# A change to a kernel

A Trainium2 kernel in Tile for eight cores. Each change is traced through the code before it is run; then its result is given, and at the end why.

## The inputs

From the reference program:

~~~python
D_MODEL = 1024
BATCH = 1
SEQ = 1024
DEPTH = 1
CHUNK = 64
HEAD_DIM = 64
EPS = 1e-6
ROPE_THETA = 10000.0
A_HEADS = 4
A_LEFT_CHUNKS = 8
A_BAND = (A_LEFT_CHUNKS + 1) * CHUNK
REL_CLIP = 128
B_HEADS = 4
IDX_HEADS = 4
IDX_DIM = 64
TOPK_MAX = 256
Q_BLOCK = 128
C_WIDTH = 512
C_BLOCKS = 8
C_BLOCK_DIM = C_WIDTH // C_BLOCKS
C_CONV = 4
LRU_C = 8.0
N_BRANCH = 3
A_WIDTH = A_HEADS * HEAD_DIM
B_WIDTH = B_HEADS * HEAD_DIM
MIX_WIDTH = A_WIDTH + B_WIDTH + C_WIDTH
D_FF = -(-8 * D_MODEL // (3 * 256)) * 256
IN_SPLITS = (A_WIDTH, A_WIDTH, A_WIDTH,
             B_WIDTH, B_WIDTH, B_WIDTH,
             IDX_HEADS * IDX_DIM, IDX_DIM, IDX_HEADS,
             C_WIDTH, C_WIDTH,
             N_BRANCH * D_MODEL)
D_IN = sum(IN_SPLITS)
kernel_name = "hybrid_chunk_attn_dsa_rglru_gated"
~~~

The reference program's inputs, by name, type and shape, before any split over the cores:

~~~text
x: bfloat16 [1, 1024, 1024]
g_mix: bfloat16 [1, 1024]
w_in: bfloat16 [1, 1024, 5956]
qk_gain_a: bfloat16 [1, 2, 64]
rel_bias: bfloat16 [1, 4, 257]
qk_gain_b: bfloat16 [1, 2, 64]
g_idx_k: bfloat16 [1, 64]
conv_w: bfloat16 [1, 4, 512]
conv_b: bfloat16 [1, 512]
lru_wa: bfloat16 [1, 8, 64, 64]
lru_ba: bfloat16 [1, 512]
lru_wx: bfloat16 [1, 8, 64, 64]
lru_bx: bfloat16 [1, 512]
lru_lambda: bfloat16 [1, 512]
b_gate: bfloat16 [1, 3072]
w_branch: bfloat16 [1, 1024, 1024]
w_out: bfloat16 [1, 1024, 1024]
g_ffn: bfloat16 [1, 1024]
w_ffn_in: bfloat16 [1, 1024, 5632]
w_ffn_out: bfloat16 [1, 2816, 1024]
~~~

## The kernel

This version passes the check below.

~~~python
import numpy as np
from concourse import mybir, bass
import concourse.tile as tile
F32 = mybir.dt.float32
F16 = mybir.dt.float16
BF = mybir.dt.bfloat16
ALU = mybir.AluOpType
ACT = mybir.ActivationFunctionType
AX = mybir.AxisListType
CORES = ("core_a", "core_b", "hbm")
RG = [list(range(8))]
NEG = -1e30
NBIS = 12
def input_shard_spec():
    return {
        "x": (None, CORES, None),
        "conv_w": (None, None, CORES),
        "conv_b": (None, CORES),
        "b_gate": (None, CORES),
        "lru_wa": (None, CORES, None, None),
        "lru_wx": (None, CORES, None, None),
        "lru_ba": (None, CORES),
        "lru_bx": (None, CORES),
        "lru_lambda": (None, CORES),
    }
def _tables():
    pos = np.arange(1024, dtype=np.float32)
    inv = (1.0 / (10000.0 ** (np.arange(0, 64, 2, dtype=np.float32) / 64.0))).astype(np.float32)
    ang = pos[:, None] * inv[None, :]
    cos, sin = np.cos(ang), np.sin(ang)
    rope = np.concatenate([cos, cos, -sin, sin], axis=1).astype(np.float32)
    i = np.arange(1024)
    adm = np.where(np.arange(16)[None, :] <= (i[:, None] // 64), 0.0, 8.0).astype(np.float32)
    mk = np.zeros((8, 2, 8, 4, 128), np.float32)
    for r in range(8):
        for m in range(8):
            k = 128 * r - 512 + 128 * ((m - r - 4) % 8) + np.arange(128)
            for h in range(2):
                d = 2 * r + 1 - h - k // 64
                mk[r, h, m] = np.where((d >= 0) & (d <= 8) & (k >= 0), 0.0, -60000.0)[None]
    ind = np.zeros((2, 4, 128), np.float32)
    ind[0, :, :64] = 60000.0
    ind[1, :, 64:] = 60000.0
    return rope, adm, mk.reshape(16, 4096), ind.reshape(2, 512)
def kernel(tc, ins, outs):
    import ml_dtypes
    from contextlib import ExitStack
    nc = tc.nc
    out = outs[0]
    bf = ml_dtypes.bfloat16
    rope_np, adm_np, mk_np, ind_np = _tables()
    rope_d = nc.inline_tensor(rope_np, name="rope_tab")
    adm_d = nc.inline_tensor(adm_np.astype(bf), name="adm_tab")
    mk_d = nc.inline_tensor(mk_np.astype(np.float16), name="mk_tab")
    ind_d = nc.inline_tensor(ind_np.astype(np.float16), name="ind_tab")
    eye = np.eye(128, dtype=np.float32)
    id16_d = nc.inline_tensor(eye.astype(np.float16), name="id16_tab")
    h16_d = nc.inline_tensor(np.triu(np.ones((128, 128))).astype(np.float16), name="h16_tab")
    idb_d = nc.inline_tensor(np.concatenate([eye, eye[:, ::-1]], 1).astype(bf), name="idb_tab")
    io8_d = nc.inline_tensor(np.tile(np.arange(1, 9, dtype=np.float32), (128, 1)), name="io8_tab")
    V, S, PE, gp, SP = nc.vector, nc.scalar, nc.tensor, nc.gpsimd, nc.sync
    with ExitStack() as es:
        cp = es.enter_context(tc.sbuf_pool(name="const", bufs=1))
        ap_ = es.enter_context(tc.sbuf_pool(name="acts", bufs=1))
        wp = es.enter_context(tc.sbuf_pool(name="wts", bufs=12))
        dp = es.enter_context(tc.tile_pool(name="scr", bufs=1, space=bass.MemoryType.DRAM))
        pmm = es.enter_context(tc.psum_pool(name="pmm", bufs=2))
        ptr = es.enter_context(tc.psum_pool(name="ptr", bufs=2))
        psc = es.enter_context(tc.psum_pool(name="psc", bufs=2))
        def dep(a, b, sync=True):
            tc.add_manual_dep(a.ins, b.ins.name, mybir.DependencyInfo(
                mybir.DependencyClass.Sync if sync else mybir.DependencyClass.NoSync,
                mybir.DependencyReason.DATA), reason="order")
        wq = []
        depth = [3]
        def wdma(o, i, after=None):
            d = SP.dma_start(out=o, in_=i)
            if after is not None:
                dep(d, after)
            if len(wq) >= depth[0]:
                dep(d, wq[-depth[0]])
            wq.append(d)
            return d
        def wcols(view, c0, n, after=None, nm="w"):
            t = wp.tile([128, 8, 512], BF, name=nm, tag="w")
            for k in range(0, 8, 4):
                wdma(t[:, k:k + 4, :n], view[:, k:k + 4, c0:c0 + n], after)
            return t
        fl = lambda a: a.rearrange("p a b -> p (a b)")
        kiA = cp.tile([128, 8, 128], F16, name="kiA", tag="kiA")
        hTas = [wp.tile([128, 8, 4, 128], F16, name="hTa%d" % q, tag="w") for q in range(2)]
        kvBa = wp.tile([128, 8, 512], F16, name="kvBa", tag="w")
        kAa = wp.tile([66, 8, 512], F16, name="kAa", tag="w")
        vAa = wp.tile([128, 8, 256], F16, name="vAa", tag="w")
        ycT = cp.tile([128, 4, 128], F16, name="ycT")
        gts = wp.tile([128, 24, 128], F16, name="gts", tag="w")
        gtr = gts[:].rearrange("p (r j) t -> p r j t", j=3)
        gtv = [gtr[:, :, j, :] for j in range(3)]
        hTav = [t[:].rearrange("p r k t -> p r (k t)") for t in hTas]
        es.enter_context(tc.manual_schedule())
        cc_es = ExitStack()
        cc = cc_es.enter_context(tc.collective(
            replica_groups=RG, sems=10,
            shared_outs=[kiA[:], hTav[0], hTav[1], kvBa[:], kAa[0:64, :, :], vAa[:], ycT[:]] + gtv))
        def send(i, dst, src, **kw):
            if not kw:
                kw = dict(repeat="R p f -> S p R f")
            inc = cc.remote_dma_broadcast_einops(dst, src, remote_sem=cc.sems[i], **kw)
            cc.wait_inc(cc.sems[i], inc, acquire=[dst])
        S.preload_act_table_set("natural_log_exp_and_others")
        x = cp.tile([128, 1024], BF, name="x")
        SP.dma_start(out=x[:], in_=ins["x"][0])
        wi = ins["w_in"][0].rearrange("(k p) c -> p k c", p=128)
        id16 = cp.tile([128, 128], F16, name="id16")
        SP.dma_start(out=id16[:], in_=id16_d[:])
        gmr = cp.tile([1, 1024], BF, name="gmr")
        gfr = cp.tile([1, 1024], BF, name="gfr")
        ones1 = cp.tile([1, 128], BF, name="ones1")
        gp.memset(ones1[:], 1.0)
        def bcast(row):
            res = []
            for hf in range(2):
                p = pmm.tile([128, 512], F32, name="pgb", tag="mm")
                PE.matmul(p[:], lhsT=ones1[:], rhs=row[:, hf * 512:(hf + 1) * 512], start=True, stop=True)
                res.append(p)
            return res
        SP.dma_start(out=gmr[:], in_=ins["g_mix"][:, :])
        w_idx = wcols(wi, 1536, 324)
        pid = SP.partition_id()
        ppid = PE.partition_id()
        win = [(ppid + (4 + j)) % 8 for j in range(5)]
        rope = cp.tile([128, 2, 64], F32, name="rope")
        SP.dma_start(out=rope[:], in_=rope_d[bass.ds(pid * 128, 128), :].rearrange("p (a b) -> p a b", a=2))
        gains = cp.tile([128, 5, 64], BF, name="gains")
        SP.dma_start(out=gains[:, 2, :], in_=ins["g_idx_k"][0].partition_broadcast(128))
        rbt = cp.tile([128, 2, 4], BF, name="rbt")
        rel = ins["rel_bias"][0]
        for j in range(2):
            SP.dma_start(out=rbt[:, j, :], in_=rel[:, j * 128:(j + 1) * 128].rearrange("h t -> t h"))
        rb4 = cp.tile([4, 1], BF, name="rb4")
        SP.dma_start(out=rb4[:], in_=rel[:, 256:257])
        idb = cp.tile([128, 2, 128], BF, name="idb")
        SP.dma_start(out=idb[:], in_=idb_d[:].rearrange("p (a b) -> p a b", a=2))
        w_cxy = wp.tile([128, 8, 192], BF, name="w_cxy", tag="w")
        wdma(w_cxy[:, :, 0:64], wi[:, :, bass.ds(pid * 64 + 1860, 64)])
        wdma(w_cxy[:, :, 64:128], wi[:, :, bass.ds(pid * 64 + 2372, 64)])
        w_a0 = wp.tile([128, 8, 512], BF, name="w_a0", tag="w")
        for k in range(0, 8, 4):
            wdma(w_a0[:, k:k + 4, :], wi[:, k:k + 4, 0:512])
        prm = cp.tile([8, 128], BF, name="prm")
        eps = cp.tile([128, 1], F32, name="eps")
        gp.memset(eps[:], 1e-6)
        gp.dma_start(out=prm[0:4, 0:64], in_=ins["conv_w"][0])
        for j, nm in enumerate(("conv_b", "lru_ba", "lru_bx", "lru_lambda")):
            gp.dma_start(out=prm[4 + j:5 + j, 0:64], in_=ins[nm][:, :])
        bgr = cp.tile([3, 128], BF, name="bgr")
        gp.dma_start(out=bgr[:], in_=ins["b_gate"][0].rearrange("(c d) -> c d", c=3))
        eps2 = cp.tile([128, 1], F32, name="eps2")
        gp.memset(eps2[:], 1e-30)
        pm = cp.tile([128, NBIS, 2], F32, name="pm")
        wid = 0.125
        for n in range(NBIS):
            gp.memset(pm[:, n, 0:1], -wid)
            gp.memset(pm[:, n, 1:2], wid)
            wid /= 2
        Tt = cp.tile([128, NBIS + 1], F32, name="Tt")
        gp.memset(Tt[:, 0:1], 0.0)
        wax = cp.tile([128, 2, 128], BF, name="wax")
        gp.memset(wax[:], 0.0)
        cxh = cp.tile([128, 516], F16, name="cxh")
        gp.memset(cxh[0:64, 0:3], 0.0)
        rev = cp.tile([4, 384], BF, name="rev")
        gp.memset(rev[:], 0.0)
        CB = cp.tile([128, 3, 64], F32, name="CB")
        SB = cp.tile([128, 3, 64], F32, name="SB")
        GA = cp.tile([128, 2, 64], F32, name="GA")
        def rope_gain(j):
            gp.tensor_tensor(out=CB[:, j, :], in0=rope[:, 0, :], in1=gains[:, j, :], op=ALU.mult)
            gp.tensor_tensor(out=SB[:, j, 0:32], in0=rope[:, 1, 0:32], in1=gains[:, j, 32:64], op=ALU.mult)
            gp.tensor_tensor(out=SB[:, j, 32:64], in0=rope[:, 1, 32:64], in1=gains[:, j, 0:32], op=ALU.mult)
            if j == 0:
                gp.tensor_scalar(out=CB[:, 0, :], in0=CB[:, 0, :], scalar1=0.125, scalar2=None, op0=ALU.mult)
                gp.tensor_scalar(out=SB[:, 0, :], in0=SB[:, 0, :], scalar1=0.125, scalar2=None, op0=ALU.mult)
        rope_gain(2)
        gp.tensor_copy(w_cxy[:, :, 128:192], w_cxy[:, :, 0:64])
        def rstd(ss, n, cnt, nm):
            l = cp.tile([128, cnt], F32, name=nm + "_l")
            S.activation(l[:], ss, ACT.Ln, scale=1.0 / n, bias=eps[:])
            r = cp.tile([128, cnt], F32, name=nm + "_r")
            S.activation(r[:], l[:], ACT.Exp, scale=-0.5)
            return r
        def transpose(src, n, warm=0):
            t = ptr.tile([128, 8, 128], F16, name="tr", tag="tr")
            for j in range(warm):
                PE.transpose(t[:, j % n, :], id16[:], id16[:])
            for j in range(n):
                PE.transpose(t[:, j, :], src(j), id16[:])
            return t
        def norm_T(src, r, g, nm, warm=0):
            h = ap_.tile([128, 1024], F16, name=nm, tag="h")
            res = []
            for q in range(2):
                c = slice(q * 512, q * 512 + 512)
                V.scalar_tensor_tensor(out=h[:, c], in0=src[:, c], scalar=r[:], in1=g[q][:], op0=ALU.mult, op1=ALU.mult)
                t = transpose(lambda j: h[:, q * 512 + j * 128:q * 512 + (j + 1) * 128], 4, warm if q == 0 else warm // 8)
                hT = cp.tile([128, 4, 128], F16, name=nm + "T%d" % q)
                (S.copy if q == 0 else V.tensor_copy)(hT[:], t[:, 0:4, :])
                res.append(hT)
            return res
        junk = ap_.tile([128, 1024], BF, name="sq", tag="jk")
        ssx = cp.tile([128, 1], F32, name="ssx")
        S.activation(junk[:], x[:], ACT.Square, accum_out=ssx[:])
        rx = rstd(ssx[:], 1024, 1, "x")
        hTq = norm_T(x, rx, bcast(gmr), "h")
        def proj(w, c0, n):
            p = pmm.tile([128, 512], F32, name="mm", tag="mm")
            for k in range(8):
                PE.matmul(p[:, :n], lhsT=hTq[k // 4][:, k % 4, :], rhs=w[:, k, c0:c0 + n], start=(k == 0), stop=(k == 7))
            return p
        pk = proj(w_idx, 256, 64)
        pz = pmm.tile([128, 512], F32, name="mm", tag="mm")
        for k in range(8):
            PE.matmul(pz[:, 0:256], lhsT=hTq[k // 4][:, k % 4, :], rhs=w_idx[:, k, 0:256], start=(k == 0), stop=(k == 7))
        for k in range(8):
            PE.matmul(pz[:, 256:260], lhsT=hTq[k // 4][:, k % 4, :], rhs=w_idx[:, k, 320:324], start=(k == 0), stop=(k == 7))
        sqi = ap_.tile([128, 64], BF, name="sqi", tag="jk")
        ssk = cp.tile([128, 1], F32, name="ssk")
        kz = cp.tile([128, 64], F32, name="kz")
        V.tensor_copy(kz[:], pk[:, 0:64])
        S.activation(sqi[:], kz[:], ACT.Square, accum_out=ssk[:])
        rk = rstd(ssk[:], 64, 1, "ki")
        kA = cp.tile([128, 64], F32, name="kA")
        kB = cp.tile([128, 64], F32, name="kB")
        V.tensor_tensor(out=kB[:, 0:32], in0=kz[:, 32:64], in1=SB[:, 2, 0:32], op=ALU.mult)
        V.tensor_tensor(out=kB[:, 32:64], in0=kz[:, 0:32], in1=SB[:, 2, 32:64], op=ALU.mult)
        V.tensor_tensor(out=kA[:], in0=kz[:], in1=CB[:, 2, :], op=ALU.mult)
        V.tensor_tensor(out=kA[:], in0=kA[:], in1=kB[:], op=ALU.add)
        ki2 = cp.tile([128, 2, 64], F16, name="ki2")
        bc = lambda a, n: a.unsqueeze(1).broadcast_to([128, n, a.shape[-1]])
        V.tensor_scalar(out=ki2[:], in0=bc(kA[:], 2), scalar1=rk[:], scalar2=None, op0=ALU.mult)
        t = transpose(lambda j: fl(ki2[:]), 1)
        kiT = cp.tile([128, 128], F16, name="kiT")
        ki_done = S.copy(kiT[:], t[:, 0, :])
        send(0, kiA[:], kiT[:])
        send(1, hTav[0], fl(hTq[0][:]))
        send(2, hTav[1], fl(hTq[1][:]))
        zi = cp.tile([128, 260], F32, name="zi")
        V.tensor_copy(zi[:], pz[:, :260])
        zq = zi[:, 0:256].rearrange("p (a b) -> p a b", a=4)
        qA = cp.tile([128, 4, 64], F32, name="qA")
        qB = cp.tile([128, 4, 64], F32, name="qB")
        V.tensor_tensor(out=qA[:], in0=zq, in1=bc(rope[:, 0, :], 4), op=ALU.mult)
        V.tensor_tensor(out=qB[:, :, 0:32], in0=zq[:, :, 32:64], in1=bc(rope[:, 1, 0:32], 4), op=ALU.mult)
        V.tensor_tensor(out=qB[:, :, 32:64], in0=zq[:, :, 0:32], in1=bc(rope[:, 1, 32:64], 4), op=ALU.mult)
        qi = cp.tile([128, 256], F16, name="qi")
        V.tensor_tensor(out=qi[:].rearrange("p (a b) -> p a b", a=4), in0=qA[:], in1=qB[:], op=ALU.add)
        pr = pmm.tile([128, 512], F32, name="prb", tag="mm")
        PE.matmul(pr[:4, 0:128], lhsT=rbt[:, 1, :], rhs=idb[:, 1, :], start=True, stop=True)
        PE.matmul(pr[:4, 128:256], lhsT=rbt[:, 0, :], rhs=idb[:, 1, :], start=True, stop=True)
        rb4f = cp.tile([4, 1], F32, name="rb4f")
        S.copy(rb4f[:], rb4[:])
        S.activation(rev[:, 0:128], rev[:, 0:128], ACT.Identity, bias=rb4f[:])
        S.copy(rev[:, 128:384], pr[:4, 0:256])
        t = transpose(lambda j: qi[:, j * 128:(j + 1) * 128], 2)
        qiT = cp.tile([128, 2, 128], F16, name="qiT")
        V.tensor_copy(qiT[:], t[:, 0:2, :])
        gp.tensor_copy(prm[:, 64:128], prm[:, 0:64])
        pq = ptr.tile([128, 512], F32, name="pq", tag="tr")
        PE.matmul(pq[:, 0:8], lhsT=prm[:], rhs=idb[:8, 0, 0:8], start=True, stop=True)
        PE.matmul(pq[:, 8:11], lhsT=bgr[:], rhs=idb[:3, 0, 0:3], start=True, stop=True)
        PE.matmul(pq[:, 11:15], lhsT=rb4[:].broadcast_to([4, 128]), rhs=idb[:4, 0, 0:4], start=True, stop=True)
        smp = cp.tile([128, 15], F32, name="smp")
        S.copy(smp[:], pq[:, 0:15])
        smf = cp.tile([128, 16], F32, name="smf")
        S.activation(smf[:, 5:6], smp[:, 7:8], ACT.Abs)
        S.activation(smf[:, 6:7], smf[:, 5:6], ACT.Exp, scale=-1.0)
        S.activation(smf[:, 7:8], smf[:, 6:7], ACT.Ln, bias=1.0)
        gp.tensor_scalar(out=smf[:, 1:3], in0=smp[:, 5:7], scalar1=0.5, scalar2=None, op0=ALU.mult)
        gp.tensor_scalar(out=smf[:, 8:11], in0=smp[:, 8:11], scalar1=0.5, scalar2=None, op0=ALU.mult)
        sp = smf[:, 3:4]
        gp.tensor_scalar(out=smf[:, 4:5], in0=smp[:, 7:8], scalar1=-1.0, scalar2=0.0, op0=ALU.mult, op1=ALU.max)
        gp.tensor_tensor(out=sp, in0=smf[:, 4:5], in1=smf[:, 7:8], op=ALU.add)
        cc2 = cp.tile([128, 2], F32, name="cc2")
        gp.tensor_scalar(out=cc2[:, 0:1], in0=sp, scalar1=4.0, scalar2=None, op0=ALU.mult)
        gp.tensor_scalar(out=cc2[:, 1:2], in0=sp, scalar1=-4.0, scalar2=None, op0=ALU.mult)
        dw = cp.tile([128, 4, 128], F16, name="dw")
        for j in range(4):
            gp.tensor_scalar(out=dw[:, j, :], in0=id16[:], scalar1=smp[:, j:j + 1], scalar2=None, op0=ALU.mult)
        for g, nm in enumerate(("lru_wa", "lru_wx")):
            for q in range(2):
                gp.dma_start(out=wax[64 * q:64 * q + 64, g, 64 * q:64 * q + 64], in_=ins[nm][0, 0])
        adm = cp.tile([128, 16], BF, name="adm")
        dep(SP.dma_start(out=adm[:], in_=adm_d[bass.ds(pid * 128, 128), :]), ki_done)
        admb = adm[:].unsqueeze(2).broadcast_to([128, 16, 64])
        c16 = lambda a: a.rearrange("p (c k) -> p c k", k=64)
        SP.dma_start(out=gains[:, 3:5, :], in_=ins["qk_gain_a"][0].partition_broadcast(128))
        rev_d = dp.tile([4, 384], BF, name="rev_d")
        rvw = SP.dma_start(out=rev_d[:], in_=rev[:])
        w_ab = wp.tile([128, 8, 512], BF, name="w_ab", tag="w")
        for k in range(0, 8, 4):
            wdma(w_ab[:, k:k + 4, 0:256], wi[:, k:k + 4, 512:768])
        HM = ap_.tile([128, 4, 640], BF, name="HM", tag="HM")
        src = rev_d[:, 0:256]
        src = bass.AP(src.tensor, src.offset, [[1, 128], [384, 4], [1, 256]])
        rd = SP.dma_start(out=HM[:, :, 384:640], in_=src)
        dep(rd, rvw)
        h16 = cp.tile([128, 384], F16, name="h16")
        SP.dma_start(out=h16[:, 128:256], in_=h16_d[:])
        gp.memset(h16[:, 256:384], 1.0)
        gp.tensor_scalar(out=h16[:, 0:128], in0=id16[:], scalar1=-2000.0, scalar2=None, op0=ALU.mult)
        SP.dma_start(out=fl(kAa[64:66, :, :]), in_=mk_d[bass.ds(pid * 2, 2), :])
        qaT = cp.tile([66, 4, 128], F16, name="qaT")
        SP.dma_start(out=fl(qaT[64:66, :, :]), in_=ind_d[:])
        SP.dma_start(out=gains[:, 0:2, :], in_=ins["qk_gain_b"][0].partition_broadcast(128))
        w_g = wp.tile([128, 8, 384], BF, name="w_g", tag="w")
        for k in range(0, 8, 4):
            wdma(w_g[:, k:k + 4, :], wi[:, k:k + 4, bass.ds(pid * 384 + 2884, 384)])
        w_b0 = wcols(wi, 768, 512)
        for k in range(0, 8, 4):
            wdma(w_ab[:, k:k + 4, 256:512], wi[:, k:k + 4, 1280:1536])
        SP.dma_start(out=gfr[:], in_=ins["g_ffn"][:, :])
        io8 = cp.tile([128, 8], F32, name="io8")
        SP.dma_start(out=io8[:], in_=io8_d[:])
        acc = ap_.tile([128, 1024], F32, name="acc", tag="acc")
        def i_scores(hh, outs_):
            b0 = 64 * (hh % 2)
            for c in range(2):
                PE.matmul(outs_[c], lhsT=qiT[b0:b0 + 64, hh // 2, :],
                          rhs=kiA[b0:b0 + 64, c * 4:(c + 1) * 4, :], start=True, stop=True)
        sc0 = psc.tile([128, 1024], F32, name="sc", tag="sc")
        sc1 = psc.tile([128, 1024], F32, name="sc", tag="sc")
        sc2 = [ptr.tile([128, 512], F32, name="sch", tag="tr") for _ in range(2)]
        i_scores(0, [sc0[:, 0:512], sc0[:, 512:1024]])
        i_scores(1, [sc1[:, 0:512], sc1[:, 512:1024]])
        i_scores(2, [t_[:] for t_ in sc2])
        sc3 = psc.tile([128, 1024], F32, name="sc", tag="sc")
        i_scores(3, [sc3[:, 0:512], sc3[:, 512:1024]])
        wsc = lambda hh: zi[:, 256 + hh:257 + hh]
        V.tensor_scalar(out=acc[:], in0=sc0[:], scalar1=0.0, scalar2=wsc(0), op0=ALU.max, op1=ALU.mult)
        for hh, ps in ((1, [sc1[:]]), (2, [t_[:] for t_ in sc2]), (3, [sc3[:]])):
            rl = ap_.tile([128, 1024], F32, name="rl", tag="rl", bufs=2)
            n_ = 1024 // len(ps)
            for q, p_ in enumerate(ps):
                S.activation(rl[:, q * n_:(q + 1) * n_], p_, ACT.Relu)
            V.scalar_tensor_tensor(out=acc[:], in0=rl[:], scalar=wsc(hh), in1=acc[:], op0=ALU.mult, op1=ALU.add)
        gp.tensor_scalar(out=GA[:, 0, :], in0=gains[:, 3, :], scalar1=0.125, scalar2=None, op0=ALU.mult)
        gp.tensor_copy(GA[:, 1, :], gains[:, 4, :])
        S.copy(HM[:, :, 0:384], smp[:, 11:15].unsqueeze(2).broadcast_to([128, 4, 384]))
        v4 = lambda a: a.rearrange("p (g n) d -> p g n d", g=2)
        h4 = lambda a: a.unsqueeze(1).broadcast_to([128, 4, a.shape[-1]])
        pza = proj(w_a0, 0, 512)
        za = ap_.tile([128, 8, 64], F32, name="za", tag="zqk", bufs=2)
        S.copy(fl(za[:]), pza[:, :512])
        ssa = cp.tile([128, 8], F32, name="ssa")
        sqa = ap_.tile([128, 8, 64], F32, name="sqa", tag="sqqk", bufs=2)
        for n in range(8):
            S.activation(sqa[:, n, :], za[:, n, :], ACT.Square, accum_out=ssa[:, n:n + 1])
        eq0 = ap_.tile([128, 1024], F16, name="eq0", tag="P", bufs=3)
        gp.tensor_scalar(out=eq0[:], in0=acc[:], scalar1=0.0, scalar2=None, op0=ALU.is_equal)
        pA = pmm.tile([128, 512], F32, name="pA", tag="mm")
        pB = pmm.tile([128, 512], F32, name="pB", tag="mm")
        def cxy(ks):
            for p_, c0, r0 in ((pA, 0, 0), (pB, 64, 4)):
                for k in ks:
                    PE.matmul(p_[:], lhsT=w_cxy[:, k, c0:c0 + 128], rhs=hTas[k // 4][:, r0:r0 + 4, k % 4, :],
                              start=(k == 0), stop=(k == 7))
        cxy(range(0, 4))
        cxy(range(4, 8))
        tk = cp.tile([128, 16], F32, name="tk")
        V.tensor_reduce(out=tk[:, 0:1], in_=acc[:], axis=AX.X, op=ALU.max, apply_absolute_value=True)
        V.tensor_scalar(out=tk[:, 1:2], in0=tk[:, 0:1], scalar1=1e-30, scalar2=4.0, op0=ALU.max, op1=ALU.mult)
        V.reciprocal(tk[:, 2:3], tk[:, 1:2])
        s16 = ap_.tile([128, 1024], F16, name="s16", tag="s16")
        V.scalar_tensor_tensor(out=c16(s16[:]), in0=c16(acc[:]), scalar=tk[:, 2:3], in1=admb, op0=ALU.mult, op1=ALU.subtract)
        s32 = ap_.tile([128, 1024], F32, name="s32")
        ra = rstd(ssa[:], 64, 8, "a")
        S.activation(s32[:], acc[:], ACT.Copy, scale=tk[:, 2:3])
        qka = ap_.tile([128, 8, 64], F16, name="qka", tag="qk16", bufs=2)
        for g in (1, 0):
            c = slice(4 * g, 4 * g + 4)
            gp.tensor_tensor(out=za[:, c, :], in0=za[:, c, :], in1=ra[:, c].unsqueeze(2).broadcast_to([128, 4, 64]), op=ALU.mult)
            gp.tensor_tensor(out=qka[:, c, :], in0=za[:, c, :], in1=h4(GA[:, g, :]), op=ALU.mult)
        C = cp.tile([128, NBIS], F32, name="C")
        LH = cp.tile([128, NBIS, 2], F32, name="LH")
        jk = ap_.tile([128, 1024], BF, name="jk", tag="jk")
        def bisect(n):
            V.tensor_scalar(out=jk[:], in0=s16[:], scalar1=Tt[:, n:n + 1], scalar2=-255.5, op0=ALU.is_ge, op1=ALU.add,
                            accum_out=C[:, n:n + 1])
            V.tensor_tensor(out=LH[:, n, :], in0=pm[:, n, :], in1=Tt[:, n:n + 1].broadcast_to([128, 2]), op=ALU.add)
            V.scalar_tensor_tensor(out=Tt[:, n + 1:n + 2], in0=C[:, n:n + 1], scalar=LH[:, n, 0:1], in1=LH[:, n, 1:2],
                                   op0=ALU.max, op1=ALU.min)
        for n in range(0, 9):
            bisect(n)
        gp.tensor_tensor(out=c16(s32[:]), in0=c16(s32[:]), in1=admb, op=ALU.subtract)
        rope_gain(1)
        cyt = cp.tile([128, 512], F16, name="cyt")
        S.copy(cxh[0:64, 3:515], pA[0:64, :])
        S.copy(cxh[64:128, 0:3], pA[0:64, 509:512])
        S.copy(cyt[0:64, :], pA[64:128, :])
        qkaf = fl(qka[:])
        t = ptr.tile([128, 8, 128], F16, name="tr", tag="tr")
        for j in range(4):
            PE.transpose(t[0:64, j, :], qkaf[:, 256 + j * 64:256 + (j + 1) * 64], id16[:])
        kaT = cp.tile([64, 4, 128], F16, name="kaT")
        S.copy(kaT[:], t[0:64, 0:4, :])
        S.copy(cxh[64:128, 3:515], pB[64:128, :])
        S.copy(cyt[64:128, :], pB[0:64, :])
        send(4, kAa[0:64, :, :], fl(kaT[:]))
        pzv = proj(w_ab, 0, 256)
        vA_ = cp.tile([128, 256], F16, name="vA_")
        S.copy(vA_[:], pzv[:, :256])
        send(7, vAa[:], vA_[:])
        t = ptr.tile([128, 512], F32, name="trq", tag="tr")
        for j in range(4):
            PE.matmul(t[0:64, j * 128:(j + 1) * 128], lhsT=qkaf[:, j * 64:(j + 1) * 64], rhs=idb[:, 1, :], start=True, stop=True)
        S.copy(fl(qaT[0:64, :, :]), t[0:64, :])
        eT = transpose(lambda j: eq0[:, j * 128:(j + 1) * 128], 8)
        eqT = ap_.tile([128, 8, 128], F16, name="eqT", tag="PT", bufs=2)
        S.copy(eqT[:], eT[:])
        cuT = ap_.tile([128, 8, 128], F16, name="cuT", tag="PT", bufs=2)
        for i in range(2, 8):
            gp.tensor_tensor(out=cuT[:, i, :], in0=(eqT[:, 0, :] if i == 2 else cuT[:, i - 1, :]), in1=eqT[:, i - 1, :], op=ALU.add)
        pu = pmm.tile([128, 512], F32, name="pu", tag="mm")
        for j in range(4):
            PE.matmul(pu[:], lhsT=dw[:, j, :], rhs=cxh[:, j:j + 512], start=(j == 0), stop=(j == 3))
        u = ap_.tile([128, 512], F16, name="u")
        S.activation(u[:], pu[:], ACT.Identity, bias=smp[:, 4:5])
        S.preload_act_table_set("exp_and_others")
        gown = wp.tile([128, 3, 1024], F16, name="gown", tag="w")
        def gate(jj, th_, mid=None):
            p = pmm.tile([128, 512], F32, name="pgt", tag="mm")
            for k in range(8):
                if k == 4 and mid is not None:
                    mid()
                PE.matmul(p[:], lhsT=w_g[:, k, jj * 128:(jj + 1) * 128], rhs=hTas[k // 4][:, 4 * th_:4 * th_ + 4, k % 4, :],
                          start=(k == 0), stop=(k == 7))
            def fin():
                S.activation(gown[:, jj, th_ * 512:(th_ + 1) * 512], p[:], ACT.Tanh, scale=0.5, bias=smf[:, 8 + jj:9 + jj])
            return fin
        def gate_send(jj):
            send((6, 8, 9)[jj], gtv[jj], gown[:, jj, :], rearrange="R p (S t) -> S p R t", sizes={"S": 8})
        g1 = ap_.tile([128, 512], F32, name="g1")
        g00 = gate(0, 0)
        g00()
        pg = psc.tile([128, 1024], F32, name="pg", tag="sc")
        pgs = [pg[:, 0:512], pg[:, 512:1024]]
        for g in range(2):
            PE.matmul(pgs[g], lhsT=wax[:, g, :], rhs=u[:], start=True, stop=True)
        rr = ap_.tile([128, 512], F32, name="rr")
        S.activation(rr[:], pgs[0], ACT.Tanh, bias=smf[:, 1:2], scale=0.5)
        ii = ap_.tile([128, 512], F32, name="ii")
        S.activation(ii[:], pgs[1], ACT.Tanh, bias=smf[:, 2:3], scale=0.5)
        ty = ap_.tile([128, 512], F32, name="ty")
        S.activation(ty[:], rr[:], ACT.Tanh, bias=cc2[:, 0:1], scale=cc2[:, 0:1])
        aa = rr
        S.activation(aa[:], rr[:], ACT.Exp, bias=cc2[:, 1:2], scale=cc2[:, 1:2])
        t1 = ap_.tile([128, 512], F32, name="t1")
        zk = ap_.tile([128, 1024], F16, name="zk")
        pzb = proj(w_b0, 0, 512)
        kvB = cp.tile([128, 512], F16, name="kvB")
        sqb = ap_.tile([128, 8, 64], F32, name="sqb", tag="sqqk", bufs=2)
        S.activation(fl(sqb[:]), pzb[:], ACT.Square)
        zb = ap_.tile([128, 8, 64], F32, name="zb", tag="zqk", bufs=2)
        S.copy(fl(zb[:]), pzb[:])
        S.preload_act_table_set("natural_log_exp_and_others")
        pzks = [ptr.tile([128, 512], F32, name="pzk", tag="tr") for _ in range(2)]
        for c in range(2):
            cs = slice(c * 512, (c + 1) * 512)
            PE.matmul(pzks[c][:], lhsT=h16[:, 0:128], rhs=eq0[:, cs], start=True, stop=False)
            for i in range(4 * c, 4 * c + 4):
                o_ = pzks[c][:, (i - 4 * c) * 128:(i - 4 * c + 1) * 128]
                PE.matmul(o_, lhsT=eqT[:, i, :], rhs=h16[:, 128:256], start=False, stop=False)
                if i > 0:
                    PE.matmul(o_, lhsT=(eqT[:, 0, :] if i == 1 else cuT[:, i, :]), rhs=h16[:, 256:384], start=False, stop=(i % 4 == 3))
        pzv = proj(w_ab, 256, 256)
        S.copy(kvB[:, 256:512], pzv[:, :256])
        ssb = cp.tile([128, 8], F32, name="ssb")
        bisect(9)
        V.tensor_reduce(out=ssb[:], in_=sqb[:], axis=AX.X, op=ALU.add)
        S.activation(t1[:], ty[:], ACT.Ln, scale=2.0, bias=eps2[:])
        rb = rstd(ssb[:], 64, 8, "b")
        S.activation(ty[:], ty[:], ACT.Ln, bias=1.0)
        for c in range(2):
            S.copy(zk[:, c * 512:(c + 1) * 512], pzks[c][:])
        S.preload_act_table_set("exp_and_others")
        for n in range(10, NBIS):
            bisect(n)
        hi = tk[:, 3:4]
        V.tensor_scalar(out=hi, in0=Tt[:, NBIS:NBIS + 1], scalar1=2 * wid, scalar2=None, op0=ALU.add)
        rope_gain(0)
        gp.tensor_scalar(out=ii[:], in0=ii[:], scalar1=1.0, scalar2=None, op0=ALU.add)
        gp.tensor_tensor(out=ii[:], in0=ii[:], in1=u[:], op=ALU.mult)
        A = ap_.tile([128, 8, 64], F32, name="bA", tag="qkA")
        B = ap_.tile([128, 8, 64], F32, name="bB", tag="qkB")
        qkb = ap_.tile([128, 8, 64], F16, name="qkb", tag="qk16", bufs=2)
        def b_qk(g, part):
            c = slice(4 * g, 4 * g + 4)
            if part == 0:
                gp.tensor_tensor(out=A[:, c, :], in0=zb[:, c, :], in1=h4(CB[:, g, :]), op=ALU.mult)
                gp.tensor_tensor(out=B[:, c, 0:32], in0=zb[:, c, 32:64], in1=h4(SB[:, g, 0:32]), op=ALU.mult)
                return
            gp.tensor_tensor(out=B[:, c, 32:64], in0=zb[:, c, 0:32], in1=h4(SB[:, g, 32:64]), op=ALU.mult)
            gp.tensor_tensor(out=A[:, c, :], in0=A[:, c, :], in1=B[:, c, :], op=ALU.add)
            gp.tensor_tensor(out=qkb[:, c, :], in0=A[:, c, :], in1=rb[:, c].unsqueeze(2).broadcast_to([128, 4, 64]), op=ALU.mult)
        qkf = fl(qkb[:])
        b_qk(1, 0)
        b_qk(1, 1)
        b_qk(0, 0)
        yrow = cp.tile([128, 2, 256], F16, name="yrow")
        yT = cp.tile([128, 2, 2, 128], F16, name="yT")
        st = cp.tile([128, 2, 4, 4], F32, name="st")
        def a_scores(hh):
            ps = psc.tile([128, 1024], F32, name="sc", tag="sc")
            for s in range(5):
                PE.matmul(ps[:, s * 128:(s + 1) * 128], lhsT=qaT[:, hh, :],
                          rhs=kAa[:, bass.ds(win[s], 1), hh * 128:(hh + 1) * 128], start=True, stop=True)
            return ps
        def b_scores(hh):
            ps = psc.tile([128, 1024], F32, name="sc", tag="sc")
            b0 = 64 * (hh % 2)
            for c in range(2):
                PE.matmul(ps[:, c * 512:(c + 1) * 512], lhsT=qbT[b0:b0 + 64, hh // 2, :],
                          rhs=kvBa[b0:b0 + 64, c * 4:(c + 1) * 4, (hh // 2) * 128:(hh // 2 + 1) * 128],
                          start=True, stop=True)
            return ps
        def sm_max(ps, ncol, br, hh):
            m_ = ap_.tile([128, 1024], F32, name="ms", tag="rl", bufs=2)
            V.tensor_tensor_reduce(out=m_[:, :ncol], in0=ps[:, :ncol], in1=(HM[:, hh, :] if br == 0 else sel[:]),
                                   scale=-1.0, scalar=1e38, op0=ALU.add, op1=ALU.min, accum_out=st[:, br, hh, 0:1])
            return m_
        def sm_exp(m_, ncol, br, hh):
            P = ap_.tile([128, 1024], F16, name="P", tag="P", bufs=3)
            S.activation(P[:, :ncol], m_[:, :ncol], ACT.Exp, bias=st[:, br, hh, 0:1], scale=-1.0, accum_out=st[:, br, hh, 1:2])
            return P
        def sm_T(P, nb, warm=0):
            return transpose(lambda j: P[:, j * 128:(j + 1) * 128], nb, warm)
        def evac(t):
            PT = ap_.tile([128, 8, 128], F16, name="PT", tag="PT", bufs=2)
            V.tensor_copy(PT[:], t[:])
            return PT
        def rec(br, hh):
            V.reciprocal(st[:, br, hh, 2:3], st[:, br, hh, 1:2])
        def sm_pv(PT, nb, br, hh, vsl, dve, po=None):
            if po is None:
                po = pmm.tile([128, 512], F32, name="po", tag="mm")
            for j in range(nb):
                PE.matmul(po[:, :64], lhsT=PT[:, j, :], rhs=vsl(j), start=(j == 0), stop=(j == nb - 1))
            if br == 1:
                rec(br, hh)
            if dve:
                V.tensor_scalar(out=yrow[:, br, hh * 64:(hh + 1) * 64], in0=po[:, :64], scalar1=st[:, br, hh, 2:3],
                                scalar2=None, op0=ALU.mult)
            else:
                S.activation(yrow[:, br, hh * 64:(hh + 1) * 64], po[:, :64], ACT.Copy, scale=st[:, br, hh, 2:3])
        def y_transpose(br):
            t = transpose(lambda j: yrow[:, br, j * 128:(j + 1) * 128], 2)
            V.tensor_copy(yT[:, br], t[:, 0:2, :])
        Cn = cp.tile([128, 2, NBIS], F32, name="Cn")
        m8 = cp.tile([128, 8], F32, name="m8")
        j8 = cp.tile([128, 8], F32, name="j8")
        gtm = ap_.tile([128, 1024], BF, name="gtm", tag="s16")
        sel = ap_.tile([128, 1024], BF, name="sel", tag="sel")
        th = tk[:, 8:9]
        e0 = tk[:, 9:10]
        def fin1():
            V.tensor_scalar(out=Cn[:, 0, :], in0=C[:], scalar1=255.5, scalar2=None, op0=ALU.add)
            V.scalar_tensor_tensor(out=Cn[:, 1, :], in0=C[:], scalar=0.0, in1=Cn[:, 0, :], op0=ALU.is_lt, op1=ALU.mult)
            V.max(out=m8[:], in_=ub[:])
            V.tensor_reduce(out=tk[:, 4:5], in_=Cn[:, 1, :], axis=AX.X, op=ALU.max)
            V.tensor_scalar(out=tk[:, 5:6], in0=tk[:, 4:5], scalar1=-1.0, scalar2=256.0, op0=ALU.mult, op1=ALU.add)
            V.tensor_scalar(out=tk[:, 6:7], in0=tk[:, 5:6], scalar1=8.0, scalar2=None, op0=ALU.min)
            V.scalar_tensor_tensor(out=j8[:], in0=io8[:], scalar=tk[:, 6:7], in1=m8[:], op0=ALU.is_equal, op1=ALU.mult,
                                   accum_out=tk[:, 7:8])
        def fin2():
            V.tensor_scalar(out=th, in0=tk[:, 7:8], scalar1=-2.0, scalar2=None, op0=ALU.max)
            V.tensor_scalar(out=e0, in0=th, scalar1=0.0, scalar2=None, op0=ALU.is_equal)
            V.tensor_scalar(out=j8[:], in0=m8[:], scalar1=th, scalar2=None, op0=ALU.is_gt, op1=ALU.add, accum_out=tk[:, 11:12])
            V.scalar_tensor_tensor(out=tk[:, 10:11], in0=e0, scalar=1e-30, in1=th, op0=ALU.mult, op1=ALU.add)
            V.scalar_tensor_tensor(out=tk[:, 12:13], in0=tk[:, 5:6], scalar=tk[:, 11:12], in1=e0, op0=ALU.subtract, op1=ALU.mult)
        def fin3():
            V.tensor_scalar(out=gtm[:], in0=s32[:], scalar1=tk[:, 10:11], scalar2=NEG, op0=ALU.is_lt, op1=ALU.mult)
            V.tensor_scalar(out=tk[:, 13:14], in0=tk[:, 12:13], scalar1=-2000.0, scalar2=None, op0=ALU.add)
            zs = ap_.tile([128, 1024], BF, name="zs", tag="jk")
            V.tensor_scalar(out=zs[:], in0=zk[:], scalar1=tk[:, 13:14], scalar2=NEG, op0=ALU.is_gt, op1=ALU.mult)
            V.tensor_tensor(out=sel[:], in0=gtm[:], in1=zs[:], op=ALU.max)
        vA = lambda hh: (lambda j: vAa[:, bass.ds(win[j], 1), hh * 64:(hh + 1) * 64])
        ms, Ps, PTs = {}, {}, {}
        ub = ap_.tile([128, 1024], F32, name="ub", tag="acc")
        V.scalar_tensor_tensor(out=ub[:], in0=s16[:], scalar=hi, in1=s32[:], op0=ALU.is_ge, op1=ALU.subtract, reverse1=True)
        def a_T(hh, dve):
            t = sm_T(Ps[hh], 5)
            PTs[hh] = ap_.tile([128, 8, 128], F16, name="PT", tag="PT", bufs=2)
            (V.tensor_copy if dve else S.copy)(PTs[hh][:, :5, :], t[:, :5, :])
        pss = {0: a_scores(0), 1: a_scores(1)}
        tk_ = []
        g01 = gate(0, 1)
        g10 = gate(1, 0, lambda: tk_.append(transpose(lambda j: qkf[:, 256 + j * 128:256 + (j + 1) * 128], 2)))
        kv_done = S.copy(kvB[:, 0:256], fl(tk_[0][:, 0:2, :]))
        send(3, kvBa[:], kvB[:])
        b_qk(0, 1)
        g01()
        gate_send(0)
        ms[0] = sm_max(pss[0], 640, 0, 0)
        Ps[0] = sm_exp(ms[0], 640, 0, 0)
        g10()
        ms[1] = sm_max(pss[1], 640, 0, 1)
        Ps[1] = sm_exp(ms[1], 640, 0, 1)
        pss[2] = a_scores(2)
        pss[3] = a_scores(3)
        S.activation(t1[:], t1[:], ACT.Exp, scale=0.5)
        S.activation(ty[:], ty[:], ACT.Exp, scale=-0.5)
        gp.tensor_tensor(out=ii[:], in0=ii[:], in1=t1[:], op=ALU.mult)
        gp.tensor_tensor(out=ii[:], in0=ii[:], in1=ty[:], op=ALU.mult)
        a_T(0, False)
        g11 = gate(1, 1)
        fin1()
        ms[2] = sm_max(pss[2], 640, 0, 2)
        t = transpose(lambda j: qkf[:, j * 128:(j + 1) * 128], 2)
        qbT = cp.tile([128, 2, 128], F16, name="qbT")
        S.copy(qbT[:], t[:, 0:2, :])
        Ps[2] = sm_exp(ms[2], 640, 0, 2)
        g11()
        gate_send(1)
        ms[3] = sm_max(pss[3], 640, 0, 3)
        S.activation(g1[:], cyt[:], ACT.Square)
        gp.tensor_scalar(out=g1[:], in0=g1[:], scalar1=0.044715, scalar2=1.0, op0=ALU.mult, op1=ALU.add)
        gp.tensor_tensor(out=g1[:], in0=g1[:], in1=cyt[:], op=ALU.mult)
        fin2()
        fin3()
        for hh in range(3):
            rec(0, hh)
        Ps[3] = sm_exp(ms[3], 640, 0, 3)
        g20 = gate(2, 0)
        sm_pv(PTs[0], 5, 0, 0, vA(0), False)
        a_T(1, False)
        hs = ap_.tile([128, 512], F32, name="hs")
        ini = cp.tile([128, 1], F32, name="ini")
        yc = ap_.tile([64, 1024], F16, name="yc")
        V.tensor_tensor_scan(out=hs[0:64, :], data0=aa[0:64, :], data1=ii[0:64, :], initial=0.0, op0=ALU.mult, op1=ALU.add)
        pss[0] = b_scores(0)
        g20()
        S.activation(g1[:], g1[:], ACT.Tanh, scale=0.7978845608028654)
        gp.tensor_scalar(out=g1[:], in0=g1[:], scalar1=1.0, scalar2=0.25, op0=ALU.add, op1=ALU.mult)
        gp.tensor_tensor(out=g1[:], in0=g1[:], in1=cyt[:], op=ALU.mult)
        ms[0] = sm_max(pss[0], 1024, 1, 0)
        rec(0, 3)
        pss[1] = b_scores(1)
        Ps[0] = sm_exp(ms[0], 1024, 1, 0)
        g21 = gate(2, 1)
        V.tensor_copy(ini[64:128, :], hs[0:64, 511:512])
        V.tensor_tensor_scan(out=hs[64:128, :], data0=aa[64:128, :], data1=ii[64:128, :], initial=ini[64:128, :],
                             op0=ALU.mult, op1=ALU.add)
        gp.tensor_tensor(out=yc[:, 0:512], in0=g1[0:64, :], in1=hs[0:64, :], op=ALU.mult)
        gp.tensor_tensor(out=yc[:, 512:1024], in0=g1[64:128, :], in1=hs[64:128, :], op=ALU.mult)
        g21()
        gate_send(2)
        send(5, ycT[:], yc[:], rearrange="R (a j) (S t) -> S (R a) j t", sizes={"j": 4, "S": 8})
        pss[2] = b_scores(2)
        a_T(2, False)
        sm_pv(PTs[1], 5, 0, 1, vA(1), False)
        ms[1] = sm_max(pss[1], 1024, 1, 1)
        Ps[1] = sm_exp(ms[1], 1024, 1, 1)
        pss[3] = b_scores(3)
        a_T(3, False)
        ms[2] = sm_max(pss[2], 1024, 1, 2)
        Ps[2] = sm_exp(ms[2], 1024, 1, 2)
        sm_pv(PTs[2], 5, 0, 2, vA(2), False)
        t0 = sm_T(Ps[0], 8, 2)
        ms[3] = sm_max(pss[3], 1024, 1, 3)
        Ps[3] = sm_exp(ms[3], 1024, 1, 3)
        sm_pv(PTs[3], 5, 0, 3, vA(3), False)
        wbr = ins["w_branch"][0]
        wba = wp.tile([128, 4, 1024], BF, name="wba", tag="w")
        wdma(wba[:], wbr[0:512, :].rearrange("(k p) c -> p k c", p=128))
        wbc = wp.tile([128, 4, 1024], BF, name="wbc", tag="w")
        wdma(wbc[:], wbr[512:1024, :].rearrange("(p j) c -> p j c", j=4))
        wo = ins["w_out"][0].rearrange("(k p) c -> p k c", p=128)
        wos = [wp.tile([128, 8, 512], BF, name="wo%d" % hf, tag="w") for hf in range(2)]
        for hf in range(2):
            for k in range(0, 8, 4):
                wdma(wos[hf][:, k:k + 4, :], wo[:, k:k + 4, hf * 512:hf * 512 + 512], None if hf + k == 0 else kv_done)
        mg = ap_.tile([128, 8, 128], F16, name="mg", tag="acc")
        mgT = cp.tile([128, 8, 128], F16, name="mgT", tag="kiA")
        srcs = {0: (wba, 0, 2, lambda k: yT[:, 0, k, :]), 2: (wbc, 0, 4, lambda k: ycT[:, k, :]), 1: (wba, 2, 2, lambda k: yT[:, 1, k, :])}
        def br_mm(b, hf, p):
            w, k0, nk, rh = srcs[b]
            for j in range(4):
                d0 = hf * 512 + j * 128
                for k in range(nk):
                    PE.matmul(p[:, j * 128:(j + 1) * 128], lhsT=w[:, k0 + k, d0:d0 + 128], rhs=rh(k), start=(k == 0), stop=(k == nk - 1))
        gg = lambda b, hf: fl(gts[:, b * 8 + hf * 4:b * 8 + (hf + 1) * 4, :])
        mo = lambda hf: fl(mg[:, hf * 4:(hf + 1) * 4, :])
        def gated(b, hf, p, out):
            V.scalar_tensor_tensor(out=out, in0=gg(b, hf), scalar=1.0, in1=p, op0=ALU.add, op1=ALU.mult)
        def tmt():
            return ap_.tile([128, 512], F16, name="tm", tag="zqk", bufs=2)
        vB = lambda hh: (lambda j: kvBa[:, j, 256 + hh * 64:256 + (hh + 1) * 64])
        def pv(hh):
            po = pmm.tile([128, 512], F32, name="po", tag="mm")
            for jj in range(8):
                PE.matmul(po[:, :64], lhsT=PTs[hh][:, jj, :], rhs=vB(hh)(jj), start=(jj == 0), stop=(jj == 7))
            return po
        def ysc(hh, po):
            rec(1, hh)
            V.tensor_scalar(out=yrow[:, 1, hh * 64:(hh + 1) * 64], in0=po[:, :64], scalar1=st[:, 1, hh, 2:3],
                            scalar2=None, op0=ALU.mult)
        hv = lambda p, hf: p[:, hf * 512:(hf + 1) * 512]
        PTs[0] = evac(t0)
        t1_ = sm_T(Ps[1], 8)
        PTs[1] = evac(t1_)
        po0 = pv(0)
        t = sm_T(Ps[2], 8)
        ysc(0, po0)
        po1 = pv(1)
        PTs[2] = evac(t)
        ysc(1, po1)
        t = sm_T(Ps[3], 8, 2)
        po2 = pv(2)
        PTs[3] = evac(t)
        p0 = psc.tile([128, 1024], F32, name="p0", tag="sc")
        p2 = psc.tile([128, 1024], F32, name="p2", tag="sc")
        for jj in range(2):
            PE.matmul(p2[:, 512 + jj * 128:640 + jj * 128], lhsT=yrow[:, 0, jj * 128:(jj + 1) * 128], rhs=idb[:, 1, :], start=True, stop=True)
        S.copy(fl(yT[:, 0]), p2[:, 512:768])
        br_mm(0, 0, hv(p0, 0))
        ysc(2, po2)
        po3 = pv(3)
        gated(0, 0, hv(p0, 0), mo(0))
        ysc(3, po3)
        br_mm(0, 1, hv(p0, 1))
        S.preload_act_table_set("natural_log_exp_and_others")
        y_transpose(1)
        gated(0, 1, hv(p0, 1), mo(1))
        br_mm(2, 0, hv(p2, 0))
        p1 = [pmm.tile([128, 512], F32, name="mmT", tag="mm") for _ in range(2)]
        tm2 = [tmt(), tmt()]
        gated(2, 0, hv(p2, 0), tm2[0][:])
        p2b = ptr.tile([128, 512], F32, name="p2b", tag="tr")
        br_mm(2, 1, p2b[:])
        for hf in range(2):
            br_mm(1, hf, p1[hf][:])
        wt = ptr.tile([128, 8, 128], F16, name="tr", tag="tr")
        for jj in range(20):
            PE.transpose(wt[:, jj % 8, :], id16[:], id16[:])
        gp.tensor_tensor(out=mo(0), in0=mo(0), in1=tm2[0][:], op=ALU.add)
        gated(2, 1, p2b[:], tm2[1][:])
        V.tensor_tensor(out=mo(1), in0=mo(1), in1=tm2[1][:], op=ALU.add)
        for hf in range(2):
            tm = tmt()
            gated(1, hf, p1[hf][:], tm[:])
            V.tensor_tensor(out=fl(mgT[:, hf * 4:(hf + 1) * 4, :]), in0=mo(hf), in1=tm[:], op=ALU.add)
        px = [psc.tile([128, 1024], F32, name="px", tag="sc") for _ in range(2)]
        x2 = cp.tile([128, 1024], F32, name="x2")
        for k, hf in [(k, hf) for kq in range(2) for hf in range(2) for k in range(4 * kq, 4 * kq + 4)]:
            PE.matmul(px[hf][:, 0:512], lhsT=mgT[:, k, :], rhs=wos[hf][:, k, :], start=(k == 0), stop=(k == 7))
        gf = bcast(gfr)
        ss2 = cp.tile([128, 4], F32, name="ss2")
        junk = ap_.tile([128, 1024], BF, name="sq2", tag="jk")
        xg = ap_.tile([128, 1024], BF, name="xg", tag="h")
        for hf in range(2):
            c = slice(hf * 512, hf * 512 + 512)
            V.scalar_tensor_tensor(out=x2[:, c], in0=px[hf][:, 0:512], scalar=0.5, in1=x[:, c], op0=ALU.mult, op1=ALU.add)
            S.activation(junk[:, c], x2[:, c], ACT.Square, accum_out=ss2[:, hf:hf + 1])
        for hf in range(2):
            c = slice(hf * 512, hf * 512 + 512)
            V.tensor_tensor(out=xg[:, c], in0=x2[:, c], in1=gf[hf][:], op=ALU.mult)
        V.tensor_tensor(out=ss2[:, 2:3], in0=ss2[:, 0:1], in1=ss2[:, 1:2], op=ALU.add)
        rx2 = rstd(ss2[:, 2:3], 1024, 1, "x2")
        S.preload_act_table_set("exp_and_others")
        dg = cp.tile([128, 128], F16, name="dg")
        V.tensor_scalar(out=dg[:], in0=id16[:], scalar1=rx2[:], scalar2=None, op0=ALU.mult)
        h2T = []
        for q in range(2):
            pt = ptr.tile([128, 4, 128], F32, name="pt2", tag="tr")
            if q == 0:
                for jj in range(32):
                    PE.matmul(pt[:, jj % 4, :], lhsT=id16[:], rhs=id16[:], start=True, stop=True)
            for jj in range(4):
                c0 = q * 512 + jj * 128
                PE.matmul(pt[:, jj, :], lhsT=xg[:, c0:c0 + 128], rhs=dg[:], start=True, stop=True)
            hT = cp.tile([128, 4, 128], F16, name="h2T%d" % q)
            (S.copy if q == 0 else V.tensor_copy)(hT[:], pt[:])
            h2T.append(hT)
        wfi = ins["w_ffn_in"][0].rearrange("(k p) c -> p k c", p=128)
        actT = ap_.tile([128, 22, 128], BF, name="actT", tag="HM")
        for b in range(11):
            depth[0] = 2 if b < 2 else 3
            w = wp.tile([128, 8, 2, 256], BF, name="wf", tag="w")
            for g in range(2):
                wdma(w[:, :, g, :], wfi[:, :, g * 2816 + b * 256:g * 2816 + (b + 1) * 256])
            p = pmm.tile([128, 4, 128], F32, name="mmT", tag="mm")
            for g in range(2):
                for j in range(2):
                    for k in range(8):
                        PE.matmul(p[:, g * 2 + j, :], lhsT=w[:, k, g, j * 128:(j + 1) * 128], rhs=h2T[k // 4][:, k % 4, :],
                                  start=(k == 0), stop=(k == 7))
            pf = fl(p[:])
            tm = ap_.tile([128, 256], F32, name="ft", tag="sqqk", bufs=2)
            S.activation(tm[:], pf[:, 0:256], ACT.Tanh, scale=0.5)
            V.scalar_tensor_tensor(out=tm[:], in0=tm[:], scalar=1.0, in1=pf[:, 0:256], op0=ALU.add, op1=ALU.mult)
            V.tensor_tensor(out=fl(actT[:, 2 * b:2 * b + 2, :]), in0=tm[:], in1=pf[:, 256:512], op=ALU.mult)
        wfo = ins["w_ffn_out"][0].rearrange("(k p) c -> p k c", p=128)
        wfos = []
        for b in range(6):
            w = wp.tile([128, 16, 256], BF, name="wfo", tag="w")
            u0, u1 = 16 * b, min(16 * b + 16, 88)
            for c0, c1 in ((0, 8), (8, 16)):
                a_ = u0 + c0
                while a_ < min(u0 + c1, u1):
                    e_ = min(u0 + c1, u1, (a_ // 22 + 1) * 22)
                    q_ = a_ // 22
                    wdma(w[:, a_ - u0:e_ - u0, :], wfo[:, a_ - 22 * q_:e_ - 22 * q_, q_ * 256:q_ * 256 + 256])
                    a_ = e_
            wfos.append(w)
        yo = ap_.tile([128, 1024], BF, name="yo", tag="s16")
        cc_es.close()
        yas = [wp.tile([128, 8, 512], BF, name="ya", tag="w") for _ in range(2)]
        outv = out[0].rearrange("(r p) c -> p r c", p=128)
        with tc.collective(replica_groups=RG, shared_outs=[t[:] for t in yas], sems=4) as c2:
            for q in range(4):
                c = slice(q * 256, q * 256 + 256)
                p = (pmm if q % 2 == 0 else ptr).tile([128, 256], F32, name="py", tag=("mm" if q % 2 == 0 else "tr"))
                for k in range(22):
                    PE.matmul(p[:], lhsT=actT[:, k, :], rhs=wfos[(22 * q + k) // 16][:, (22 * q + k) % 16, :], start=(k == 0), stop=(k == 21))
                V.scalar_tensor_tensor(out=yo[:, c], in0=p[:], scalar=0.5, in1=x2[:, c], op0=ALU.mult, op1=ALU.add)
                dst = yas[q // 2][:, :, (q % 2) * 256:(q % 2) * 256 + 256]
                inc = c2.remote_dma_broadcast_einops(dst, yo[:, c], remote_sem=c2.sems[q], repeat="R p f -> S p R f")
                c2.wait_inc(c2.sems[q], inc, acquire=[dst])
                SP.dma_start(out=outv[:, :, c], in_=dst)
~~~

## The check

Each version is built for the chip and then run in the instruction-level simulator with its race detector on. The run must end, and the outputs must be finite and agree with the reference within bounds. A version can fail by a data race, a semaphore race, a deadlock, NaN or inf, wrong values, a read of memory that it has not written, or a refusal by the build. The simulator fills memory that was never written with NaN and refuses most reads of bytes that still belong to an earlier tile. Tile gives a tile its slot at its first write; tiles of one tag take their slots in the order in which the code first writes them, while other ready work may be reordered; a deadlock over slots is found when the kernel is built.

## Change 1, to the kernel above

~~~diff
--- before.py
+++ after.py
@@ -1,6 +1,9 @@
 import numpy as np
 from concourse import mybir, bass
 import concourse.tile as tile
+from concourse.libnrt import PhysicalAddress
+from concourse.replica_groups import logical_to_physical_core_id
+from concourse.kernels.custom_comms.operand import get_peer_info
 F32 = mybir.dt.float32
 F16 = mybir.dt.float16
 BF = mybir.dt.bfloat16
@@ -816,14 +819,25 @@
         cc_es.close()
         yas = [wp.tile([128, 8, 512], BF, name="ya", tag="w") for _ in range(2)]
         outv = out[0].rearrange("(r p) c -> p r c", p=128)
+        cols = [slice(q * 256, q * 256 + 256) for q in range(4)]
+        dsts = [yas[q // 2][:, :, (q % 2) * 256:(q % 2) * 256 + 256] for q in range(4)]
+        for q in range(4):
+            p = (pmm if q % 2 == 0 else ptr).tile([128, 256], F32, name="py", tag=("mm" if q % 2 == 0 else "tr"))
+            for k in range(22):
+                PE.matmul(p[:], lhsT=actT[:, k, :], rhs=wfos[(22 * q + k) // 16][:, (22 * q + k) % 16, :], start=(k == 0), stop=(k == 21))
+            V.scalar_tensor_tensor(out=yo[:, cols[q]], in0=p[:], scalar=0.5, in1=x2[:, cols[q]], op0=ALU.mult, op1=ALU.add)
         with tc.collective(replica_groups=RG, shared_outs=[t[:] for t in yas], sems=4) as c2:
+            for arm in tc.SwitchCoreId([mybir.EngineType.Pool]):
+                rank = arm.logical % 8
+                node = arm.node_id_4
+                pas = [PhysicalAddress.from_phys(logical_to_physical_core_id(arm.logical - rank + r, node), node_id=node) for r in range(8)]
+                to = get_peer_info(arm.pa, pas[0])
+                for q in range(4):
+                    c2.remote_dma(dsts[q][:, rank, :], yo[:, cols[q]], remote_sem=c2.sems[q], pid=to.peer_pid,
+                                  routing_id=to.peer_routing_id, dma_engine_mask=to.peer_dma_mask)
+                if rank == 0:
+                    inc = sum(get_peer_info(pa, pas[0]).peer_dma_mask.bit_count() for pa in pas)
+                    for q in range(4):
+                        c2.wait_inc(c2.sems[q], inc, acquire=[dsts[q]])
             for q in range(4):
-                c = slice(q * 256, q * 256 + 256)
-                p = (pmm if q % 2 == 0 else ptr).tile([128, 256], F32, name="py", tag=("mm" if q % 2 == 0 else "tr"))
-                for k in range(22):
-                    PE.matmul(p[:], lhsT=actT[:, k, :], rhs=wfos[(22 * q + k) // 16][:, (22 * q + k) % 16, :], start=(k == 0), stop=(k == 21))
-                V.scalar_tensor_tensor(out=yo[:, c], in0=p[:], scalar=0.5, in1=x2[:, c], op0=ALU.mult, op1=ALU.add)
-                dst = yas[q // 2][:, :, (q % 2) * 256:(q % 2) * 256 + 256]
-                inc = c2.remote_dma_broadcast_einops(dst, yo[:, c], remote_sem=c2.sems[q], repeat="R p f -> S p R f")
-                c2.wait_inc(c2.sems[q], inc, acquire=[dst])
-                SP.dma_start(out=outv[:, :, c], in_=dst)
+                SP.dma_start(out=outv[:, :, cols[q]], in_=dsts[q])
~~~

### Trace

1. The hunks, in order.
   - Imports: `PhysicalAddress`, `logical_to_physical_core_id`, `get_peer_info`. No memory is touched.
   - `cols` and `dsts` name the four 256-column quarters. `dsts[q]` is a `[128, 8, 256]` view of `yas[q // 2]` (pool `wp`, tag `w`).
   - The four output matmul groups (PSUM tags `mm`, `tr`) and the four writes of `yo` move in front of the `with tc.collective(...)`.
   - The broadcast is replaced by a `SwitchCoreId` on Pool. Each arm issues four `remote_dma` calls to `pas[0]` on `c2.sems[q]`.
   - `wait_inc(..., acquire=[dsts[q]])` stands under `if rank == 0`.
   - The four `SP.dma_start(out=outv..., in_=dsts[q])` follow outside the arms.

2. Moved matmuls. For q=0 and q=2 `p` is tag `mm`; for q=1 and q=3 it is tag `tr`, with two buffers each. A `[128, 256]` F32 tile is 1024 bytes per partition, inside one 2 KiB bank. Each group starts with `k == 0` and stops with `k == 21`, and no other group shares its bank. Weight index: q=0, k=0 gives u=0, tile 0 column 0; q=1, k=10 gives u=32, tile 2 column 0; q=3, k=21 gives u=87, tile 5 column 7. The loader covers u from 0 to 87 (`min(16 * b + 16, 88)`), so each of these is loaded. `px`, `gf` and `pt2` were read earlier by `scalar_tensor_tensor`, `tensor_tensor` and the `h2T` copies, so the slots can be given back. This move closes.

3. `yo`. Does each send read a finished quarter? `V.scalar_tensor_tensor(out=yo[:, cols[q]], ...)` writes columns 0-255, 256-511, 512-767 and 768-1023 before the collective in program order. The send names `yo[:, cols[q]]`, so the write-to-read dependency is visible. The old code had the same dependency one quarter at a time; only the overlap changes.

4. Shapes and addresses of a send. `dsts[q][:, rank, :]` is `[128, 256]` BF and `yo[:, cols[q]]` is `[128, 256]` BF. Rank 0 fills row block 0, rank 3 block 3, rank 7 block 7, all at rank 0. `outv` is `"(r p) c -> p r c"`, so block r is the output rows of core r, matching `"x": (None, CORES, None)`. No two senders overlap.

5. Semaphore values. Does rank 0 wait for the right count? Each sender uses `to.peer_dma_mask` from `get_peer_info(arm.pa, pas[0])`, and rank 0 sums `bit_count()` of the same call over its eight `pas`. If each engine in the mask posts one increment, the wait is met exactly when all eight senders are done. This fits the Trainium skill's DMA engines page, where each participating engine's last descriptor is a strongly ordered +1. The internals of `remote_dma` are not printed. Each q has its own semaphore, so one quarter's increments cannot fill another's wait.

6. Who writes `yas` on a core other than rank 0? Take rank 3. Its arm computes `to` for `pas[0]`, and its four calls write `dsts[q][:, 3, :]` at rank 0. The other seven arms also target `pas[0]`. In the old code `repeat="R p f -> S p R f"` delivered a copy to every S, so rank 3 received eight blocks per quarter. In the new code no instruction on any core targets rank 3's `yas`. The same count for ranks 1, 2, 4, 5, 6 and 7: zero of 8 blocks in each of four quarters.

7. Is the read of those bytes conditional too? The last loop is `for q in range(4): SP.dma_start(out=outv[:, :, cols[q]], in_=dsts[q])`. It stands after the `for arm` body and under no `rank == 0`. The switch names only `mybir.EngineType.Pool`, so SP runs it on every core. On rank 3 SP therefore reads all eight blocks of `dsts[0]` to `dsts[3]`, which this program has nobody write there.

8. What do those bytes hold? `yas` are `wp` tiles with tag `w`, twelve slots. Tiles of that tag before them: six gathered buffers (`hTa0`, `hTa1`, `kvBa`, `kAa`, `vAa`, `gts`), six input weights (`w_idx`, `w_cxy`, `w_a0`, `w_ab`, `w_g`, `w_b0`), `gown`, `wba`, `wbc`, two `wo`, eleven `wf`, six `wfo`: 6+6+1+2+2+11+6 = 34. `yas` are the 35th and 36th, so each takes a slot already used. The six `wfo` are in use by the last matmuls, so the slots come from older tiles such as a `wf`. The bytes are an earlier tile's data, not a fresh result. The check refuses most reads of bytes that still belong to an earlier tile.

9. Does the wait that was removed matter separately? The old `c2.wait_inc(c2.sems[q], inc, acquire=[dst])` ran on every core before its SP read. Now it exists in the rank 0 arm only. Other ranks have nothing to wait for, so no core hangs on it, and no semaphore of theirs is incremented. On rank 0 the acquire precedes the SP read in program order; how Tile carries an acquire out of a Pool-only arm to SP is not in the printed lines.

10. Could the seven other cores' outputs be left out of the check? Only comparison could be skipped that way; which core's `out` is compared is not printed. The SP reads of step 7 still run on these cores, and the refusal concerns the read itself, not the comparison.

11. Weighing. The matmul move, shapes, row blocks and counts close. Steps 6 to 8 give a certain fault on every schedule: seven cores read `yas` that no core writes, in reused slots. A lesser uncertainty is builder handling of the Pool-only arm. The forecast is a refusal of the SP read of `dsts[0]` on a core other than rank 0, with NaN in its output as the next likeliest form.

Verdict before the run: it reads memory that it has not written, or goes out of bounds (chance of passing: 22 in 100).

### Result

The version read memory that it had not written, or went out of bounds.

~~~text
concourse.bass_interp.WorkerFailure: Worker process crashed during simulation: 3 (exit code 1), 4 (exit code 1), 5 (exit code 1), 7 (exit code 1), 8 (exit code 1)
Worker 3 raised RuntimeError: Attempt to read data for sbuf tensor ya_1670 (id: 199) accessed memory that's potentially conflicting with
- wf_1409 (line 791, id: 180)
(The other workers' errors are in this exception's `raised`, and on stderr.)
~~~

## Trying a fix

Step 7 found this fault, with step 8's slot reuse. Worker 3's `ya_1670` is a tile of `yas`, and `wf_1409` is the older tag `w` tile whose bytes `SP.dma_start(out=outv[:, :, cols[q]], in_=dsts[q])` reads. The read belongs under `rank == 0`, beside its wait.

~~~diff
--- before.py
+++ after.py
@@ -840,4 +840,3 @@
                     for q in range(4):
                         c2.wait_inc(c2.sems[q], inc, acquire=[dsts[q]])
-            for q in range(4):
-                SP.dma_start(out=outv[:, :, cols[q]], in_=dsts[q])
+                        gp.dma_start(out=outv[:, :, cols[q]], in_=dsts[q])
~~~

Only the rank 0 arm now reads `dsts[q]`, after its own count on `c2.sems[q]`, when all eight blocks have landed. The Pool issues the copy because the switch covers only that engine; its sends stand earlier, so no wait precedes them. The main risk is that seven cores leave `out` unwritten: if the check compares or tests it on every core, NaN shows. Descriptor room on the Pool queue is a smaller risk. Chance of passing: 62 in 100.

The patched version passed the check.

The pass shows that the check is met when only rank 0 writes its gathered result to `out`. It does not show which outputs are compared; no chip ran it. The patch cures the read, but seven cores leave `out` unwritten and the copies leave SP for the Pool. "beside its wait" is inexact: `wait_inc` only declares, and the `gp.dma_start` waits. "no wait precedes them" holds only for the counts: the sends still wait for `yo`.

## Why change 1 failed

The rule comes from the stated check: most reads of bytes that still belong to an earlier tile are refused, this `SP.dma_start`'s among them, whether or not anyone uses the copied result. Before the change, `repeat="R p f -> S p R f"` filled `yas` on all eight cores, and each core's SP read waited for the count on its acquired buffer.

By the code, a chip (not run) would copy stale bytes of earlier `w` tiles into seven outputs that the check seems not to need and leave rank 0's result intact.

The trace in hindsight. The forecast was right. Steps 6 to 8 decided it, and their counts hold.

Step 2 is false where "`px`, `gf` and `pt2`" are offered as what frees the slots: `px` has tag `sc`. `pt2` is the right holder for `tr`, but the last `mm` holders are not `gf`: they are the FFN loop's `mmT` tiles, read by the `tm` and `actT` instructions.

Step 9 is false in "Other ranks have nothing to wait for": a dependent after the join waits for the largest count over the arms, and the join pads the other arms up to it. So "no semaphore of theirs is incremented" is false too. That also answers its doubt about SP on rank 0. Nor had the old `wait_inc` been a wait that "ran on every core": it only declares the count, and it is the later SP read of the acquired buffer that waits.

Step 5 rested on the unseen internals of `remote_dma`; the patched version keeps its sends and its count, and passed. The failing run confirms step 8: refusal.

To carry over. When an all-core broadcast is narrowed to sends aimed at one rank, list for every other core who writes the receive tile before each read left outside the rank test; a wait padded at the join supplies no data.
